# A change to a kernel

A Trainium2 kernel in Tile. Each change is traced through the code before it is run; then its result is given, and at the end why.

## The inputs

From the reference program:

~~~python
D_MODEL = 1024
BATCH = 1
SEQ = 512
DEPTH = 1
DEC_BATCH = 1
DEC_SEQ = 256
PAST_LEN = 128
RWKV_HEADS = 8
RWKV_HEAD_DIM = 64
RWKV_WIDTH = RWKV_HEADS * RWKV_HEAD_DIM
DECAY_LORA = 64
ICLR_LORA = 64
GATE_LORA = 128
RET_HEADS = 4
RET_HEAD_DIM = 128
RET_WIDTH = RET_HEADS * RET_HEAD_DIM
RET_CHUNK = 128
ROPE_BASE = 10000.0
D_FF = 2816
RWKV_COLS = 3 * RWKV_WIDTH + DECAY_LORA + ICLR_LORA + GATE_LORA
RET_COLS = 4 * RET_WIDTH
IN_COLS = RWKV_COLS + RET_COLS + 2 * D_MODEL
ALPHA = (2.0 * DEPTH) ** 0.25
BETA = (8.0 * DEPTH) ** -0.25
LN_EPS = 1e-5
RWKV_GN_EPS = 64e-5
RET_GN_EPS = 1e-6
F32 = jnp.float32
kernel_name = 'hybrid_rwkv7_retention_macaron_encoder'
_first_inputs = setup_inputs
_narrow_inputs = setup_inputs
~~~

The reference program's inputs, by name, type and shape:

~~~text
x_prompt: float32 [1, 512, 1024]
x_sample: float32 [1, 256, 1024]
ffn1_up: float32 [1, 1024, 5632]
ffn1_down: float32 [1, 2816, 1024]
ln1_g: float32 [1, 1024]
ln1_b: float32 [1, 1024]
w_in: float32 [1, 1024, 5888]
shift_prev: float32 [1, 1792]
shift_next: float32 [1, 1792]
rwkv_w0: float32 [1, 2, 512]
rwkv_w2: float32 [1, 2, 64, 512]
rwkv_a0: float32 [1, 2, 512]
rwkv_a2: float32 [1, 2, 64, 512]
rwkv_g2: float32 [1, 128, 512]
rwkv_k_k: float32 [1, 512]
rwkv_k_a: float32 [1, 512]
rwkv_r_k: float32 [1, 8, 64]
rwkv_lnx_g: float32 [1, 512]
rwkv_lnx_b: float32 [1, 512]
w_branch_a: float32 [1, 512, 1024]
w_branch_b: float32 [1, 512, 1024]
w_out: float32 [1, 1024, 1024]
ln2_g: float32 [1, 1024]
ln2_b: float32 [1, 1024]
ffn2_up: float32 [1, 1024, 5632]
ffn2_down: float32 [1, 2816, 1024]
ln3_g: float32 [1, 1024]
ln3_b: float32 [1, 1024]
~~~

## The kernel

This version passes the check below. Parts that the changes do not touch are left out, as marked.

~~~python
from contextlib import ExitStack
import numpy as np
import concourse.bass as bass
import concourse.tile as tile
from concourse import mybir
F32 = mybir.dt.float32
F32R = mybir.dt.float32r
BF16 = mybir.dt.bfloat16
AF = mybir.ActivationFunctionType
ALU = mybir.AluOpType
AX = mybir.AxisListType
PSUM = bass.MemoryType.PSUM
DRAM = bass.MemoryType.DRAM
P = 128
D = 1024
KT = D // P
TP, TS = 512, 256
T = TP + TS
SEGS = ((0, TP), (TP, T))
FF = 2816
NF = FF // P
W = 512
NFT = W // P
NH = 64
C = 64
NC = T // C
RH = 4
ALPHA = 2.0 ** 0.25
LN_EPS = 1e-5
# ... lines 30 to 35 stand in the diff
NV = 112
class Builder:
    def __init__(self, ctx, tc, I, O, dbg=None):
# ... lines 39 to 45 stand in the diff
    def nm(self, s):
        self.n += 1
        return f"{s}{self.n}"
    def psum(self, ctx, **bufs):
        self.pb = bufs
        self.ps = ctx.enter_context(self.tc.tile_pool(name=self.nm("ps"), bufs=1, space=PSUM))
    def pool(self, ctx, name, bufs):
        return ctx.enter_context(self.tc.tile_pool(name=self.nm(name), bufs=bufs))
    def b3(self, s, pool=None):
        return (pool or self.bp).tile([P, T], F32, tag="b3", name=self.nm(s))
    def mmps(self):
        return self.ps.tile([P, T], F32, tag="mm", name=self.nm("mm"), bufs=self.pb["mm"])
    def bank(self, tag="pc"):
        return self.ps.tile([P, 512], F32, tag=tag, name=self.nm(tag), bufs=self.pb[tag])
    def small(self, w, x):
        out = []
        for a, b in SEGS:
            ps = self.bank()[:, :b - a]
            self.nc.tensor.matmul(ps, w, x[:, a:b], start=True, stop=True)
            out.append((a, b, ps))
        return out
    def dump(self, key, ap, dst=None):
        if key in self.dbg:
            self.nc.sync.dma_start(self.dbg[key] if dst is None else dst(self.dbg[key]), ap)
    def load(self, name, shape, pool=None):
        t = (pool or self.const).tile(shape, F32, name=self.nm(name))
        self.nc.sync.dma_start(t, self.I[name])
        return t
    def consts(self):
# ... lines 75 to 77 left out
        for i, v in enumerate((4 * LN_EPS, LN_EPS, 64e-5, 1e-6)):
# ... lines 79 to 83 left out
        self.ident = self.load("ident", [P, P])
        self.bones = self.load("bones", [P, P])
        self.bmean = self.const.tile([P, P], F32, name="bmean")
        nc.scalar.mul(self.bmean, self.bones, 1.0 / NH)
        self.mask = self.load("mask", [P, 1, 2, C])
        self.flip = self.load("flip", [C, C])
        self.vm = self.const.tile([P, 14], F32, name="vm")
        nc.vector.tensor_tensor(out=self.vm, in0=vec[:, V_SP:V_SP + 14], in1=vec[:, V_SN:V_SN + 14], op=ALU.add)
        nc.vector.tensor_scalar(self.vm, self.vm, -1.0, 1.0, ALU.mult, ALU.add)
        self.ka1 = self.const.tile([P, 4], F32, name="ka1")
        nc.vector.tensor_scalar(self.ka1, vec[:, V_KA:V_KA + 4], -1.0, 1.0, ALU.mult, ALU.add)
# ... lines 95 to 98 left out
    def wtile(self, src, dims):
        nc = self.nc
        n = dims[0] * dims[1]
        raw = self.wp.tile([P, D], F32, tag="wr", name=self.nm("wr"))[:, :n]
        hi = self.wp.tile([P, D], F32R, tag="wh", name=self.nm("wh"))[:, :n]
        lo = self.wp.tile([P, D], F32R, tag="wl", name=self.nm("wl"))[:, :n]
        nc.sync.dma_start(raw.rearrange("p (a b) -> p a b", b=dims[1]), src)
        nc.scalar.copy(hi, raw)
        nc.vector.tensor_tensor(out=lo, in0=raw, in1=hi.bitcast(F32), op=ALU.subtract)
        return tuple(t.rearrange("p (a b) -> p a b", b=dims[1]) for t in (hi, lo))
    def split(self, src, hi, lo):
        self.nc.scalar.copy(hi, src)
        self.nc.vector.tensor_tensor(out=lo, in0=src, in1=hi.bitcast(F32), op=ALU.subtract)
    def mm3(self, ps, wt, xs, segs=SEGS):
        wh, wl = wt
        n = len(xs)
        for k, (xh, xl) in enumerate(xs):
            for i, (w, x) in enumerate(((wh, xh), (wh, xl), (wl, xh))):
                for a, b in segs:
                    o = ps[a, b] if isinstance(ps, dict) else ps[:, a:b]
                    self.nc.tensor.matmul(o, w[:, k], x[:, a:b], start=(k == 0 and i == 0),
                                          stop=(k == n - 1 and i == 2))
    def mmf(self, ps, w, x, segs=SEGS):
        for a, b in segs:
            self.nc.tensor.matmul(ps[:, a:b], w, x[:, a:b], start=True, stop=True)
    def proj(self, i):
        ps = self.mmps()
        self.mm3(ps, self.wtile(self.I["w_in"][i], (KT, P)), self.xs)
        return ps
    def xpair(self):
        h = self.xp.tile([P, T], F32R, tag="xh", name=self.nm("xh"))
        l = self.xp.tile([P, T], F32R, tag="xl", name=self.nm("xl"))
        return h, l
    def rsqrt(self, p, eps, o, t):
        nc = self.nc
        nc.scalar.activation(o, p, AF.Ln, bias=eps)
        nc.scalar.activation(o, o, AF.Exp, scale=-0.5)
        nc.vector.tensor_tensor(out=t, in0=o, in1=o, op=ALU.mult)
        nc.vector.scalar_tensor_tensor(out=t, in0=p, scalar=eps, in1=t, op0=ALU.add, op1=ALU.mult)
        nc.vector.scalar_tensor_tensor(out=o, in0=t, scalar=3.0, in1=o, op0=ALU.subtract, op1=ALU.mult)
    def layer_norm(self, pool, z, idx, eps_i, xs, seg, out=None):
        nc = self.nc
        g0 = V_LN[idx]
        a, b = seg
        n = b - a
        t2 = lambda s: pool.tile([P, TP], F32, tag="ln" + s, name=self.nm("ln"))[:, :n]
        acc, rs, tmp = t2("a"), t2("r"), t2("t")
        nc.vector.tensor_tensor(out=acc, in0=z[0][:, a:b], in1=z[1][:, a:b], op=ALU.add)
        for k in range(2, KT):
            nc.vector.tensor_tensor(out=acc, in0=acc, in1=z[k][:, a:b], op=ALU.add)
        mean = self.bank()[:, :n]
        nc.tensor.matmul(mean, self.ones, acc, start=True, stop=True)
        acc2 = t2("a")
        for k in range(KT):
            nc.vector.tensor_tensor(out=z[k][:, a:b], in0=z[k][:, a:b], in1=mean, op=ALU.subtract)
            dst = t2("s") if k else acc2
            nc.scalar.activation(dst, z[k][:, a:b], AF.Square)
            if k:
                nc.vector.tensor_tensor(out=acc2, in0=acc2, in1=dst, op=ALU.add)
        var = self.bank()[:, :n]
        nc.tensor.matmul(var, self.ones, acc2, start=True, stop=True)
        self.rsqrt(var, self.eps[:, eps_i:eps_i + 1], rs, tmp)
        for k in range(KT):
            zk = z[k][:, a:b]
            nc.vector.scalar_tensor_tensor(out=zk, in0=zk, scalar=-0.5, in1=rs, op0=ALU.mult, op1=ALU.mult)
            nc.scalar.activation(zk, zk, AF.Identity, bias=self.vcol(g0 + 8 + k), scale=self.vcol(g0 + k))
            if xs is not None:
                self.split(zk, xs[k][0][:, a:b], xs[k][1][:, a:b])
            if out is not None:
                nc.sync.dma_start(out[:, k, a:b], zk)
    def ffn(self, z, xs, up, down, after):
# ... lines 170 to 174 left out
        with ExitStack() as ctx:
            hp = self.pool(ctx, "hp", 9)
            hs = {}
            def do_up(j):
                pg = self.mmps()
# ... lines 180 to 182 left out
                pu = self.mmps()
                self.mm3(pu, self.wtile(up[j, :, 1], (KT, P)), xs)
                nc.vector.tensor_tensor(out=s, in0=s, in1=pu, op=ALU.mult)
                h = hp.tile([P, T], F32R, tag="hh", name=self.nm("hh"))
                l = hp.tile([P, T], F32R, tag="hl", name=self.nm("hl"))
                self.split(s, h, l)
                hs[j] = (h, l)
            def do_down(ci, segs=SEGS):
                ch = chunks[ci]
                a, b = segs[0][0], segs[-1][1]
                for n in range(KT):
                    ps = self.mmps()
                    self.mm3(ps, self.wtile(down[n, :, ch[0]:ch[-1] + 1], (len(ch), P)), [hs[j] for j in ch], segs)
                    if ci == 0:
                        nc.vector.scalar_tensor_tensor(out=z[n], in0=z[n], scalar=2.0 * ALPHA, in1=ps,
                                                       op0=ALU.mult, op1=ALU.add)
                    else:
                        nc.vector.tensor_tensor(out=z[n][:, a:b], in0=z[n][:, a:b], in1=ps[:, a:b], op=ALU.add)
            for ci, ch in enumerate(chunks):
                for q, j in enumerate(ch):
# ... lines 203 to 205 left out
            for seg in SEGS:
                do_down(len(chunks) - 1, (seg,))
                after(seg)
    def rope(self, ps, hi, lo):
        nc = self.nc
        sw, t = self.b3("sw", self.rb), self.b3("rt", self.rb)
        nc.scalar.copy(sw[0:NH], ps[NH:P])
        nc.scalar.copy(sw[NH:P], ps[0:NH])
        for a, b in SEGS:
            nc.vector.tensor_tensor(out=t[:, a:b], in0=ps[:, a:b], in1=self.cos[:, :b - a], op=ALU.mult)
            nc.vector.tensor_tensor(out=sw[:, a:b], in0=sw[:, a:b], in1=self.sin[:, :b - a], op=ALU.mult)
        nc.vector.tensor_tensor(out=t, in0=t, in1=sw, op=ALU.add)
        self.split(t, hi, lo)
    def ret_pools(self, ctx):
        rp = self.rp = self.pool(ctx, "rp", 1)
        self.rb = self.pool(ctx, "rb", 3)
        self.cos = self.load("cos", [P, TP], rp)
        self.sin = self.load("sin", [P, TP], rp)
    def ret_values(self, hp):
        nc, I, rp = self.nc, self.I, self.rp
# ... lines 226 to 229 left out
        for kh in range(2):
            i = 22 + 2 * hp
            src = I["w_in"][i:i + 2, :, 4 * kh:4 * kh + 4].rearrange("w p k c -> p w k c")
# ... lines 233 to 238 left out
            ws.append((wh, wl))
        for tt in range(6):
            if tt % 3 == 0:
                pv.append(self.mmps())
            dst = pv[tt // 3][:, (tt % 3) * 256:(tt % 3) * 256 + 256]
            ts = slice(tt * P, tt * P + P)
            for k in range(KT):
                xh, xl = self.xs[k]
                wh, wl = ws[k // 4]
                for q, (x, w) in enumerate(((xh, wh), (xh, wl), (xl, wh))):
                    nc.tensor.matmul(dst, x[:, ts], w[:, :, k % 4], start=(k == 0 and q == 0),
                                     stop=(k == KT - 1 and q == 2))
            if tt % 3 < 2:
                continue
            g = tt // 3
            v = self.b3("v", self.rb)
            nc.scalar.copy(v, pv[g])
            mu = rp.tile([P, 6, 1], F32, tag="mu", name=self.nm("mu"))
            v3 = v.rearrange("p (a e) -> p a e", e=P)
            nc.vector.tensor_reduce(out=mu, in_=v3, op=ALU.add, axis=AX.X)
            nc.vector.tensor_scalar(mu, mu, 1.0 / P, None, ALU.mult)
            nc.vector.tensor_tensor(out=v3, in0=v3, in1=mu.to_broadcast([P, 6, P]), op=ALU.subtract)
            sl = slice(3 * g, 3 * g + 3)
            self.split(v.rearrange("p (a e) -> p a e", e=256), vh[:, sl], vl[:, sl])
        self.rv = (vh, vl)
        yield
    def ret_seq(self, yd):
        nc, I, rp = self.nc, self.I, self.rp
        for h in range(RH):
            if h % 2 == 0:
                yield from self.ret_values(h // 2)
            hc = slice(h % 2 * P, h % 2 * P + P)
            vh, vl = (t[:, :, hc] for t in self.rv)
            qk = []
            for part in range(2):
                hi = rp.tile([P, T], F32R, tag=f"qh{part}", name=self.nm("qh"))
                lo = rp.tile([P, T], F32R, tag=f"ql{part}", name=self.nm("ql"))
                self.rope(self.proj(14 + 4 * part + h), hi, lo)
                qk.append((hi, lo))
                yield
            (qh, ql), (kh, kl) = qk
            G = rp.tile([P, RET_W], F32, tag="G", name=self.nm("G"))
            nc.sync.dma_start(G, I["ret"][h])
            sh = rp.tile([P, 5 * TP], F32R, tag="sh", name=self.nm("sh"))
            sl = rp.tile([P, 5 * TP], F32R, tag="sl", name=self.nm("sl"))
            at = lambda a, j, n: slice(4 * a + j * n, 4 * a + j * n + n)
            segs = lambda j: [(a, b) for a, b in SEGS if a + j * P < b]
            for j in range(TP // P):
                sp_ = self.mmps()
                for a, b in segs(j):
                    js = slice(a + j * P, a + j * P + P)
                    for q, (k, x) in enumerate(((kh, qh), (kh, ql), (kl, qh))):
                        nc.tensor.matmul(sp_[:, a:b], k[:, js], x[:, a:b], start=(q == 0), stop=(q == 2))
                s = self.b3("s", self.rb)
                g0 = RET_OFF - j * P
                for a, b in segs(j):
                    nc.vector.tensor_tensor(out=s[:, a:b], in0=sp_[:, a:b], in1=G[:, g0:g0 + b - a], op=ALU.mult)
# ... lines 296 to 302 stand in the diff
            for a, b in SEGS:
                nj = (b - a) // P
                for j in range(nj):
                    for q, (v, x) in enumerate(((vh, sh), (vh, sl), (vl, sh))):
                        nc.tensor.matmul(op[:, a:b], v[:, a // P + j], x[:, at(a, j, b - a)], start=(j == 0 and q == 0),
                                         stop=(j == nj - 1 and q == 2))
            rs, sq = self.b3("ors", self.rb), self.b3("osq", self.rb)
            nc.scalar.activation(sq, op, AF.Square)
            nc.vector.tensor_tensor(out=gs, in0=op, in1=gs, op=ALU.mult)
            for a, b, var in self.small(self.onesd, sq):
                self.rsqrt(var, self.eps[:, 3:4], rs[:, a:b], sq[:, a:b])
            nc.vector.scalar_tensor_tensor(out=rs, in0=gs, scalar=-0.5, in1=rs, op0=ALU.mult, op1=ALU.mult)
            nc.sync.dma_start(yd[h], rs)
            self.dump("yb", rs, lambda d: d[:, h])
            yield
    def shift(self, i, o):
        nc = self.nc
        ps = self.proj(i)
        nc.scalar.activation(o, ps, AF.Copy, scale=self.vm[:, i:i + 1])
        for a, b in SEGS:
            nc.vector.scalar_tensor_tensor(out=o[:, a + 1:b], in0=ps[:, a:b - 1], scalar=self.vcol(V_SP + i),
                                           in1=o[:, a + 1:b], op0=ALU.mult, op1=ALU.add)
            nc.vector.scalar_tensor_tensor(out=o[:, a:b - 1], in0=ps[:, a + 1:b], scalar=self.vcol(V_SN + i),
                                           in1=o[:, a:b - 1], op0=ALU.mult, op1=ALU.add)
        return o
    def prep(self, fill):
        nc = self.nc
        dt = lambda n, w: self.dram.tile([n, P, w], F32, name=self.nm("dd"))
        self.ard, self.kbd, self.vrd, self.ydd = dt(8, 2 * T), dt(8, 2 * T), dt(8, T), dt(8, T)
        self.bvd, self.ggd = dt(4, T), dt(4, T)
        self.pcs = self.const.tile([P, 2 * NFT, NC, 1], F32, name="pcs")
        pp = self.pp
        if True:
            lo = self.load("lora", [P, 2, W], pp)
            g2 = self.load("g2", [P, W], pp)
            self.reset = pp.tile([P, NC, C], BF16, name="reset")
            nc.vector.memset(self.reset, 1.0)
            nc.vector.memset(self.reset[:, :, 0:1], 0.0)
            lt = pp.tile([P, T], F32, name="lt")
            u = self.shift(12, self.t3("t"))
            nc.scalar.activation(lt[0:64], u[0:64], AF.Tanh)
            nc.scalar.copy(lt[64:P], u[64:P])
            sg = self.shift(13, self.t3("r"))
            nc.scalar.activation(sg, sg, AF.Sigmoid)
            for f in range(NFT):
                g = self.t3("e1")
                for a, b, ps in self.small(g2[:, f * P:f * P + P], sg):
                    nc.scalar.copy(g[:, a:b], ps)
                nc.sync.dma_start(self.ggd[f], g)
            for f in range(NFT):
                self.prep_f(f, lt, lo[:, :, f * P:f * P + P], fill)
# ... lines 354 to 360 stand in the diff
        ch = lambda t: t.rearrange("p (c t) -> p c t", t=C)
        k = self.shift(4 + f, self.t3("k"))
        fill()
        kk, t, m = self.t3("kk"), self.t3("t"), self.t3("m")
        nc.scalar.activation(kk, k, AF.Copy, scale=self.vcol(V_KK + f))
        nc.scalar.activation(t, kk, AF.Square)
        for a, b, ss in self.small(self.bones, t):
            nc.vector.tensor_scalar(m[:, a:b], ss, 1e-24, 65536.0, ALU.max, ALU.mult)
        nc.scalar.activation(t, m, AF.Ln)
        nc.scalar.activation(t, t, AF.Exp, scale=-0.5)
# ... lines 371 to 374 left out
        r = self.shift(f, self.t3("r"))
        fill()
        aa = []
        for d in range(2):
            u = 2 * f + d
            rev = (lambda t: t[:, ::-1]) if d else (lambda t: t)
            e2, e1 = self.t3("e2"), self.t3("e1")
            for p, q, zw in self.small(lo[0:64, d], lt[0:64]):
                nc.scalar.activation(e1[:, p:q], zw, AF.Sigmoid, bias=self.vcol(V_W0 + 4 * d + f))
            a = self.t3("a")
            for p, q, za in self.small(lo[64:P, d], lt[64:P]):
                nc.scalar.activation(a[:, p:q], za, AF.Sigmoid, bias=self.vcol(V_A0 + 4 * d + f))
            nc.vector.tensor_tensor_scan(e2, self.reset.rearrange("p c t -> p (c t)"), rev(e1), 0.0, ALU.mult, ALU.add)
            nc.scalar.activation(e1, e2, AF.Exp, scale=-KAPPA)
            nc.scalar.activation(e2, e2, AF.Exp, scale=KAPPA)
            aa.append(a)
            fill()
            ar = pp.tile([P, NC, 2, C], F32, tag="ar", name=self.nm("ar"))
            kb = pp.tile([P, NC, 2, C], F32, tag="kb", name=self.nm("kb"))
            e1c, e2c, kkc = ch(e1), ch(e2), ch(rev(kk))
            nc.scalar.copy(self.pcs[:, u], e1c[:, :, C - 1:C])
            nc.scalar.copy(ar[:, :, 1, 0:1], kkc[:, :, 0:1])
            nc.vector.tensor_tensor(out=ar[:, :, 1, 1:C], in0=kkc[:, :, 1:C], in1=e1c[:, :, 0:C - 1], op=ALU.mult)
            nc.vector.tensor_tensor(out=ar[:, :, 0], in0=ch(rev(r)), in1=e1c, op=ALU.mult)
            kt, bt, ac = kb[:, :, 0], kb[:, :, 1], ch(rev(a))
            nc.scalar.activation(kt, ac, AF.Identity, bias=self.ka1[:, f:f + 1], scale=self.vcol(V_KA + f))
            nc.vector.tensor_tensor(out=kt, in0=kt, in1=ch(rev(k)), op=ALU.mult)
            nc.vector.tensor_tensor(out=kt, in0=kt, in1=e2c, op=ALU.mult)
            nc.vector.tensor_tensor(out=bt, in0=ac, in1=kkc, op=ALU.mult)
            nc.vector.scalar_tensor_tensor(out=bt, in0=bt, scalar=-1.0, in1=e2c, op0=ALU.mult, op1=ALU.mult)
            nc.sync.dma_start(self.ard[u], ar.rearrange("p c a t -> p (c a t)"))
            nc.sync.dma_start(self.kbd[u], kb.rearrange("p c a t -> p (c a t)"))
            fill()
        v = self.shift(8 + f, self.t3("v"))
        fill()
        vc = self.t3("vc")
        for a, b, vmean in self.small(self.bmean, v):
# ... lines 412 to 418 stand in the diff
        nc.vector.tensor_tensor(out=q, in0=q, in1=aa[1], op=ALU.add)
        nc.scalar.activation(q, q, AF.Identity, bias=self.ka2[:, f:f + 1], scale=self.vcol(V_KA + f))
        nc.vector.tensor_tensor(out=q, in0=q, in1=k, op=ALU.mult)
        nc.vector.scalar_tensor_tensor(out=q, in0=q, scalar=self.vcol(V_RK + f), in1=r, op0=ALU.mult, op1=ALU.mult)
# ... lines 423 to 544 stand in the diff
            nc.vector.tensor_tensor(out=tv, in0=x[:, 0:t, t:t + 1].to_broadcast([96, t, n]),
# ... lines 546 to 602 stand in the diff
            h = pool.tile([P, T], F32R, tag="yh", name=self.nm("yh"))
            l = pool.tile([P, T], F32R, tag="yl", name=self.nm("yl"))
            self.split(raw, h, l)
            out.append((h, l))
        return out
    def load_b3(self, src):
        t = self.b3("ld")
        self.nc.sync.dma_start(t, src)
        return t
    def finish(self, f):
        nc = self.nc
        y, y1 = self.load_b3(self.ydd[2 * f]), self.load_b3(self.ydd[2 * f + 1])
        bv, g = self.load_b3(self.bvd[f]), self.load_b3(self.ggd[f])
        nc.vector.tensor_tensor(out=y, in0=y, in1=y1, op=ALU.add)
        sq, rs = y1, self.b3("yrs")
# ... lines 618 to 621 left out
        nc.scalar.activation(y, y, AF.Identity, bias=self.vcol(V_LB + f), scale=self.vcol(V_LG + f))
        nc.vector.tensor_tensor(out=y, in0=y, in1=bv, op=ALU.add)
        nc.vector.tensor_tensor(out=y, in0=y, in1=g, op=ALU.mult)
        self.dump("ya", y, lambda dd: dd[:, f])
        return y
    def merge(self, zp, yb, gd):
        nc, I = self.nc, self.I
        with ExitStack() as ctx0:
# ... lines 630 to 636 stand in the diff
                    if part:
                        ys = self.branch((self.finish(f) for f in range(NFT)), yp)
                    else:
                        ys = self.branch((self.load_b3(yb[h]) for h in range(RH)), yp)
                    for n in range(KT):
                        s = self.load_b3(gd[g0 + n])
                        ps = self.mmps()
                        self.mm3(ps, self.wtile(I[w][n], (4, P)), ys)
                        if part:
                            nc.vector.tensor_tensor(out=s, in0=s, in1=ps, op=ALU.mult)
                            nc.vector.tensor_tensor(out=m[n], in0=m[n], in1=s, op=ALU.add)
                            h = mp.tile([P, T], F32R, tag="mh", name=self.nm("mh"))
                            l = mp.tile([P, T], F32R, tag="ml", name=self.nm("ml"))
                            self.split(m[n], h, l)
                            ms.append((h, l))
                            self.dump("mix", m[n], lambda d: d[:, n])
                        else:
                            nc.vector.tensor_tensor(out=m[n], in0=s, in1=ps, op=ALU.mult)
# ... lines 655 to 690 stand in the diff
                self.dump("x2", z[k], lambda d: d[:, k])
            self.bp = self.pool(ctx, "b3", 3)
            lp = self.pool(ctx, "lp", 2)
            self.ffn(z, self.xs, I["f2u"], I["f2d"], lambda seg: self.layer_norm(lp, z, 3, 0, None, seg, O["y"]))
    def first(self, ctx):
        nc, I = self.nc, self.I
        zp = self.pool(ctx, "zp", 8)
        self.bp = self.pool(ctx, "b3", 3)
        lp = self.pool(ctx, "lp", 2)
        z = [self.b3("z", zp) for _ in range(KT)]
        xs = [self.xpair() for _ in range(KT)]
        for a, b in SEGS:
            for k in range(KT):
                nc.sync.dma_start(z[k][:, a:b], I["xT"][:, k, a:b])
                self.split(z[k][:, a:b], xs[k][0][:, a:b], xs[k][1][:, a:b])
        self.consts()
# ... lines 707 to 713 stand in the diff
def tokens_t(a, b):
    x = np.concatenate([a.reshape(TP, D), b.reshape(TS, D)], 0)
    return np.ascontiguousarray(x.T.reshape(KT, P, T).transpose(1, 0, 2))
def host_arrays(inputs):
    g = {k: np.asarray(v) for k, v in inputs.items()}
    A = {}
    A["xT"] = tokens_t(g["x_prompt"], g["x_sample"])
    for n, (u, d) in (("1", ("ffn1_up", "ffn1_down")), ("2", ("ffn2_up", "ffn2_down"))):
        A[f"f{n}u"] = g[u][0].reshape(KT, P, 2, NF, P).transpose(3, 1, 2, 0, 4)
        A[f"f{n}d"] = g[d][0].reshape(NF, P, KT, P).transpose(2, 1, 0, 3)
    w_in = g["w_in"][0]
    cols = np.arange(w_in.shape[1])
# ... lines 726 to 730 left out
    A["w_in"] = w_in[:, cols].reshape(KT, P, 46, P).transpose(2, 1, 0, 3)
    A["w_a"] = g["w_branch_a"][0].reshape(4, P, KT, P).transpose(2, 1, 0, 3)
    A["w_b"] = g["w_branch_b"][0].reshape(4, P, KT, P).transpose(2, 1, 0, 3)
    A["w_out"] = g["w_out"][0].reshape(KT, P, KT, P).transpose(2, 1, 0, 3)
# ... lines 735 to 737 left out
    A["vec"] = np.concatenate(rows, 0).T
# ... lines 739 to 741 left out
    A["ident"] = np.eye(P, dtype=f32)
    A["bones"] = np.kron(np.eye(2), np.ones((NH, NH))).astype(f32)
    s = np.arange(C)
    strict = (s[:, None] < s[None, :]).astype(f32)
    incl = (s[:, None] <= s[None, :]).astype(f32)
    A["mask"] = np.tile(np.concatenate([incl, strict], 1), (2, 1)).reshape(P, 1, 2, C)
    A["flip"] = np.ascontiguousarray(np.eye(C, dtype=f32)[::-1])
# ... lines 749 to 755 left out
    return {k: np.ascontiguousarray(v) for k, v in A.items()}
_OUTS = {"y": (P, KT, T)}
def kernel(**inputs):
# ... lines 759 to 763 left out
    I = {k: nc.dram_tensor(f"in_{k}", v.shape, mybir.dt.from_np(v.dtype), kind="ExternalInput").ap()
         for k, v in arrays.items()}
    O = {k: nc.dram_tensor(f"out_{k}", s, F32, kind="ExternalOutput").ap() for k, s in _OUTS.items()}
    with _tile.TileContext(nc) as tc, ExitStack() as ctx:
        Builder(ctx, tc, I, O).build()
    r = _run(nc, [{f"in_{k}": v for k, v in arrays.items()}], core_ids=[0])
    y = r.results[0]["out_y"].transpose(1, 0, 2).reshape(D, T).T
    return (np.ascontiguousarray(y[:TP]).reshape(1, TP, D), np.ascontiguousarray(y[TP:]).reshape(1, TS, D))
~~~

## The check

Each version is built for the chip and then run in the instruction-level simulator with its race detector on. The run must end, and the outputs must be finite and agree with the reference within bounds. A version can fail by a data race, a semaphore race, a deadlock, NaN or inf, wrong values, a read of memory that it has not written, or a refusal by the build. The simulator fills memory that was never written with NaN and refuses most reads of bytes that still belong to an earlier tile. Tile gives a tile its slot at its first write; tiles of one tag take their slots in the order in which the code first writes them, while other ready work may be reordered; a deadlock over slots is found when the kernel is built.

## Change 1, to the kernel above

~~~diff
--- before.py
+++ after.py
@@ -30,6 +30,8 @@
 KAPPA = float(np.exp(-0.5))
 RET_OFF = 384
 RET_W = RET_OFF + TP
+NG = 9
+EARLY = 0
 V_LN = {1: 0, 2: 16, 3: 32}
 V_SP, V_SN, V_W0, V_A0 = 48, 62, 76, 84
 V_KK, V_KA, V_RK, V_LG, V_LB = 92, 96, 100, 104, 108
@@ -39,7 +41,6 @@
         self.tc, self.nc, self.I, self.O, self.dbg = tc, tc.nc, I, O, dbg or {}
         self.const = ctx.enter_context(tc.tile_pool(name="const", bufs=1))
         self.wp = ctx.enter_context(tc.tile_pool(name="wp", bufs=2))
-        self.xp = ctx.enter_context(tc.tile_pool(name="xp", bufs=8))
         self.dram = ctx.enter_context(tc.tile_pool(name="dr", bufs=1, space=DRAM))
         self.bp = None
         self.n = 0
@@ -296,7 +297,7 @@
                 for a, b in segs(j):
                     sj = at(a, j, b - a)
                     self.split(s[:, a:b], sh[:, sj], sl[:, sj])
-                yield
+                yield True
             gs = self.b3("gs", self.rb)
             nc.scalar.activation(gs, self.proj(26 + h), AF.Silu)
             op = self.mmps()
@@ -354,7 +355,7 @@
             while fill():
                 pass
     def t3(self, tag):
-        bufs = {"k": 2, "r": 2, "e1": 2, "a": 3, "vc": 2}.get(tag, 1)
+        bufs = {"k": 2, "r": 2, "e1": 2, "a": 3}.get(tag, 1)
         return self.pp.tile([P, T], F32, tag=tag, name=self.nm(tag), bufs=bufs)
     def prep_f(self, f, lt, lo, fill):
         nc, pp = self.nc, self.pp
@@ -412,7 +413,7 @@
             nc.vector.tensor_tensor(out=vc[:, a:b], in0=v[:, a:b], in1=vmean, op=ALU.subtract)
         nc.sync.dma_start(self.vrd[2 * f], vc)
         fill()
-        vr = self.t3("vc")
+        vr = self.t3("m")
         nc.scalar.copy(vr, vc[:, ::-1])
         nc.sync.dma_start(self.vrd[2 * f + 1], vr)
         q = aa[0]
@@ -423,122 +424,105 @@
         for a, b, bon in self.small(self.bones, q):
             nc.vector.tensor_tensor(out=v[:, a:b], in0=v[:, a:b], in1=bon, op=ALU.mult)
         nc.sync.dma_start(self.bvd[f], v)
-    def gate(self, i, gd):
-        t = self.sp.tile([P, T], F32, tag="gt", name=self.nm("gt"))
-        wt = self.wtile(self.I["w_in"][30 + i], (KT, P))
-        ps = {(a, b): self.bank("m1")[:, :b - a] for a, b in SEGS}
-        self.mm3(ps, wt, self.xs)
-        for (a, b), p in ps.items():
-            self.nc.scalar.activation(t[:, a:b], p, AF.Sigmoid)
+    def gate(self, i, gd, pool, ps):
+        t = self.b3("gt", pool)
+        self.mm3(ps, self.wtile(self.I["w_in"][30 + i], (KT, P)), self.xs)
+        for a, b in SEGS:
+            self.nc.scalar.activation(t[:, a:b], ps[a, b], AF.Sigmoid)
         self.nc.sync.dma_start(gd[i], t)
-    def scan(self, gd):
-        nc = self.nc
+    def segbanks(self, tag):
+        return {(a, b): self.bank(tag)[:, :b - a] for a, b in SEGS}
+    def fillers(self, yb, gd, gates):
+        for score in self.ret_seq(yb):
+            yield
+            if score and gates:
+                t = self.mmps()
+                self.gate(gates.pop(0), gd, self.gp, {(a, b): t[:, a:b] for a, b in SEGS})
+                yield
+    def scan(self, gates, gd):
         with ExitStack() as ctx:
-            self.sp = sp = self.pool(ctx, "sp", 2)
-            self.sbd = {}
-            for d in range(2):
-                for q in range(2):
-                    t = sp.tile([P, P], F32, name=self.nm("sbd"), bufs=1)
-                    nc.gpsimd.memset(t, 0.0)
-                    self.sbd[d, q] = t
+            self.sp = self.pool(ctx, "sp", NG)
             for f in range(NFT):
                 self.pair(f)
-            for i in range(2 * KT):
-                self.gate(i, gd)
+            gp = self.pool(ctx, "gp", 1)
+            for i in gates:
+                self.gate(i, gd, gp, self.segbanks("m1"))
     def pair(self, f):
-        sp = self.sp
-        us = [self.load_unit(2 * f)]
-        self.scores(*us[0])
-        self.outer(*us[0])
-        us.append(self.load_unit(2 * f + 1))
-        self.scores(*us[1])
-        x = self.invert_load([t[3] for t in us])
-        self.outer(*us[1])
-        self.invert(x)
+        nc, sp = self.nc, self.sp
+        gs = []
+        d1 = self.dram.tile([2, 2, 24, 32, 32], F32, name=self.nm("d1"))
         for d in range(2):
-            self.join(d, us[d][3])
+            for g in range(3):
+                ar, kb, vr, sc, vu = self.load_group(2 * f + d, g)
+                self.scores(ar, kb, sc)
+                for i, blk in enumerate(self.diag(sc)):
+                    nc.sync.dma_start(d1[d, i, 8 * g:8 * g + 8].rearrange("b r c -> r b c"), blk)
+                self.outer(kb, vr, sc, vu)
+                gs.append((ar, sc, vu))
+        d2 = self.invert(d1)
+        for d in range(2):
+            for g in range(3):
+                sc = gs[3 * d + g][1]
+                for i, blk in enumerate(self.diag(sc)):
+                    nc.sync.dma_start(blk, d2[d, i, 8 * g:8 * g + 8].rearrange("b r c -> r b c"))
+                self.join(sc)
+        yt = [sp.tile([P, T], F32, tag="yt", name=self.nm("yt"), bufs=2) for _ in range(2)]
+        S = {}
         for i in range(8):
             for d in range(2):
-                ar, _, _, sc, vu = us[d]
                 for q in range(2):
                     c0, n = ((4, 8), (0, 4))[q] if d else ((0, 8), (8, 4))[q]
                     if i < n:
-                        self.step(d, q, i, c0 + i, i == n - 1, ar, sc, vu, self.pcs[:, 2 * f + d])
+                        c = c0 + i
+                        S[d, q] = self.step(d, q, c % 4, S.get((d, q)), i == n - 1, *gs[3 * d + c // 4],
+                                            self.pcs[:, 2 * f + d, c], yt[d], T - C - c * C if d else c * C)
         for d in range(2):
-            ar = us[d][0]
-            yt = sp.tile([P, T], F32, tag="yt", name=self.nm("yt"), bufs=1)
-            for a, b in SEGS:
-                py = self.bank(f"st{d}")[:, :b - a]
-                for c in range(a // C, b // C):
-                    cd = NC - 1 - c if d else c
-                    self.nc.tensor.transpose(py[:, c * C - a:c * C + C - a],
-                                             ar[0:64, cd].rearrange("p a t -> p (a t)"),
-                                             self.flip if d else self.ident[0:64, 0:64])
-                self.nc.scalar.copy(yt[:, a:b], py)
-            self.nc.sync.dma_start(self.ydd[2 * f + d], yt)
-    def load_unit(self, u):
+            nc.sync.dma_start(self.ydd[2 * f + d], yt[d])
+    def load_group(self, u, g):
         nc, sp = self.nc, self.sp
-        ar = sp.tile([P, NC, 2, C], F32, tag="ar", name=self.nm("ar"), bufs=3)
-        kb = sp.tile([P, NC, 2, C], F32, tag="kb", name=self.nm("kb"), bufs=1)
-        vr = sp.tile([P, T], F32, tag="vr", name=self.nm("vr"), bufs=1)
-        nc.sync.dma_start(kb.rearrange("p c a t -> p (c a t)"), self.kbd[u])
-        nc.sync.dma_start(ar.rearrange("p c a t -> p (c a t)"), self.ard[u])
-        nc.sync.dma_start(vr, self.vrd[u])
-        sc = sp.tile([P, NC, 2, 3, C], F32, tag="sc", name=self.nm("sc"), bufs=3)
-        vu = sp.tile([P, NC, 2, C], F32, tag="vu", name=self.nm("vu"), bufs=3)
-        return ar, kb, vr, sc, vu
-    def scores(self, ar, kb, vr, sc, vu):
+        tt = lambda tag, sh, **k: sp.tile([P] + sh, F32, tag=tag, name=self.nm(tag), **k)
+        ar, kb, vr = tt("ar", [4, 2, C]), tt("kb", [4, 2, C], bufs=3), tt("vr", [4 * C], bufs=3)
+        n = 8 * C
+        nc.sync.dma_start(kb.rearrange("p c a t -> p (c a t)"), self.kbd[u, :, n * g:n * g + n])
+        nc.sync.dma_start(ar.rearrange("p c a t -> p (c a t)"), self.ard[u, :, n * g:n * g + n])
+        nc.sync.dma_start(vr, self.vrd[u, :, n // 2 * g:n // 2 * (g + 1)])
+        return ar, kb, vr, tt("sc", [4, 2, 3, C]), tt("vu", [4, 2, C])
+    def scores(self, ar, kb, sc):
         nc = self.nc
         flat = lambda t: t.rearrange("p a t -> p (a t)")
-        for g in range(3):
-            cs = slice(4 * g, 4 * g + 4)
-            pb = [self.bank().rearrange("p (c a s) -> p c a s", a=2, s=C) for _ in range(2)]
-            for i in range(4):
-                c = 4 * g + i
-                for h in range(2):
-                    hs = slice(64 * h, 64 * h + 64)
-                    nc.tensor.matmul(flat(pb[h][:, i]), flat(kb[hs, c]), flat(ar[hs, c]), start=True, stop=True)
+        for h in range(2):
+            pb = self.bank().rearrange("p (c a s) -> p c a s", a=2, s=C)
+            hs = slice(64 * h, 64 * h + 64)
+            for c in range(4):
+                nc.tensor.matmul(flat(pb[:, c]), flat(kb[hs, c]), flat(ar[hs, c]), start=True, stop=True)
+            nc.vector.tensor_tensor(out=sc[:, :, h, 0:3:2], in0=pb, in1=self.mask.to_broadcast([P, 4, 2, C]),
+                                    op=ALU.mult)
+    def diag(self, sc):
+        return [sc[64 + 32 * i:96 + 32 * i, :, :, 2, 32 * i:32 * i + 32].rearrange("p c h t -> p (c h) t")
+                for i in range(2)]
+    def outer(self, kb, vr, sc, vu):
+        nc = self.nc
+        flat = lambda t: t.rearrange("p a t -> p (a t)")
+        pt = self.bank().rearrange("p (c h s) -> p c h s", h=2, s=C)
+        for c in range(4):
+            nc.tensor.transpose(flat(pt[:, c]), flat(kb[:, c]), self.ident)
+        nc.scalar.copy(sc[:, :, :, 1], pt)
+        pt = self.bank().rearrange("p (c s) -> p c s", s=P)
+        for i in range(2):
+            nc.tensor.transpose(pt[:, i], vr[:, P * i:P * i + P], self.ident)
+        for e in range(2):
+            nc.scalar.copy(vu[0:64, e::2].rearrange("p c h t -> p c (h t)"), pt[64 * e:64 * e + 64, 0:2])
+        pw = self.bank().rearrange("p (c h s) -> p c h s", h=2, s=C)
+        for c in range(4):
             for h in range(2):
-                nc.vector.tensor_tensor(out=sc[:, cs, h, 0:3:2], in0=pb[h], in1=self.mask.to_broadcast([P, 4, 2, C]),
-                                        op=ALU.mult)
-    def outer(self, ar, kb, vr, sc, vu):
-        nc = self.nc
-        flat = lambda t: t.rearrange("p a t -> p (a t)")
-        for g in range(3):
-            cs = slice(4 * g, 4 * g + 4)
-            pt = self.bank().rearrange("p (c h s) -> p c h s", h=2, s=C)
-            for i in range(4):
-                nc.tensor.transpose(flat(pt[:, i]), flat(kb[:, 4 * g + i]), self.ident)
-            nc.scalar.copy(sc[:, cs, :, 1], pt)
-            pt = self.bank().rearrange("p (c s) -> p c s", s=P)
-            for i in range(2):
-                c0 = (4 * g + 2 * i) * C
-                nc.tensor.transpose(pt[:, i], vr[:, c0:c0 + P], self.ident)
-            for e in range(2):
-                nc.scalar.copy(vu[0:64, 4 * g + e:4 * g + 4:2].rearrange("p c h t -> p c (h t)"),
-                               pt[64 * e:64 * e + 64, 0:2])
-            pw = self.bank().rearrange("p (c h s) -> p c h s", h=2, s=C)
-            for i in range(4):
-                c = 4 * g + i
-                for h in range(2):
-                    nc.tensor.matmul(pw[64:P, i, h], sc[0:64, c, h, 2], vu[0:64, c, h], start=True, stop=True)
-            nc.scalar.copy(vu[64:P, cs], pw[64:P])
-    def invert_load(self, scs):
+                nc.tensor.matmul(pw[64:P, c, h], sc[0:64, c, h, 2], vu[0:64, c, h], start=True, stop=True)
+        nc.scalar.copy(vu[64:P], pw[64:P])
+    def invert(self, d1):
         nc, sp = self.nc, self.sp
-        d1 = self.dram.tile([2, 2, 24, 32, 32], F32, name=self.nm("d1"))
-        x = sp.tile([96, 32, 32], F32, tag="x", name=self.nm("x"), bufs=1)
-        blk = [[sc[64 + 32 * i:96 + 32 * i, :, :, 2, 32 * i:32 * i + 32].rearrange("p c h t -> p (c h) t")
-                for i in range(2)] for sc in scs]
-        for u in range(2):
-            for i in range(2):
-                nc.sync.dma_start(d1[u, i].rearrange("b r c -> r b c"), blk[u][i])
+        d2 = self.dram.tile([2, 2, 24, 32, 32], F32, name=self.nm("d2"))
+        x, xt = (sp.tile([96, 32, 32], F32, tag=t, name=self.nm(t), bufs=1) for t in ("x", "xo"))
+        tm = sp.tile([96, 240], F32, tag="xt", name=self.nm("xt"), bufs=1)
         nc.sync.dma_start(x, d1.rearrange("u i b r c -> (u i b) r c"))
-        return x, blk
-    def invert(self, xb):
-        nc, sp = self.nc, self.sp
-        x, blk = xb
-        d2 = self.dram.tile([2, 2, 24, 32, 32], F32, name=self.nm("d2"))
-        tm = sp.tile([96, 240], F32, tag="xt", name=self.nm("xt"), bufs=1)
         for t in range(30, 0, -1):
             n = 31 - t
             tv = tm[:, :t * n].rearrange("p (a b) -> p a b", b=n)
@@ -546,57 +530,58 @@
                                     in1=x[:, t:t + 1, t + 1:].to_broadcast([96, t, n]), op=ALU.mult)
             nc.vector.tensor_tensor(out=x[:, 0:t, t + 1:], in0=x[:, 0:t, t + 1:], in1=tv, op=ALU.add)
         nc.vector.memset(x.rearrange("p a b -> p (a b)")[:, ::33], 1.0)
-        nc.sync.dma_start(d2.rearrange("u i b r c -> (u i b) r c"), x)
-        for u in range(2):
-            for i in range(2):
-                nc.sync.dma_start(blk[u][i], d2[u, i].rearrange("b r c -> r b c"))
-    def join(self, d, sc):
+        nc.scalar.copy(xt.rearrange("p a b -> p b a"), x)
+        nc.sync.dma_start(d2.rearrange("u i b r c -> (u i b) r c"), xt)
+        return d2
+    def join(self, sc):
         nc, sp = self.nc, self.sp
-        xt = sp.tile([P, 24, 32], F32, tag="xtr", name=self.nm("xtr"), bufs=1)
-        sc2 = sc.rearrange("p c h a t -> p (c h) a t")[:, :, 2]
-        nc.vector.transpose(out=xt[64:96], in_=sc2[64:96, :, 0:32])
-        for lo, hi in ((0, 16), (16, 24)):
-            pq = self.bank(f"st{d}").rearrange("p (b s) -> p b s", s=32)
-            for b in range(lo, hi):
-                nc.tensor.matmul(pq[96:P, b - lo], sc2[64:96, b, 32:64], xt[64:96, b], start=True, stop=True)
-            nc.vector.tensor_copy(xt[96:P, lo:hi], pq[96:P, :hi - lo])
-            pq = self.bank(f"st{d}").rearrange("p (b s) -> p b s", s=32)
-            for b in range(lo, hi):
-                nc.tensor.matmul(pq[64:96, b - lo], xt[96:P, b], sc2[96:P, b, 32:64], start=True, stop=True)
-            nc.vector.tensor_copy(sc2[64:96, lo:hi, 32:64], pq[64:96, :hi - lo])
-    def step(self, d, s, i, c, last, ar, sc, vu, pc):
+        a = sc.rearrange("p c h a t -> p (c h) a t")
+        inv, rk = a[:, :, 2], a[:, :, 0:2]
+        xr = sp.tile([P, 2, 8, 32], F32, tag="xr", name=self.nm("xr"), bufs=2)
+        x2, m1 = xr[96:P, 0], xr[96:P, 1]
+        nc.vector.transpose(out=x2, in_=inv[96:P, :, 32:64])
+        pq = self.bank("jn").rearrange("p (a b s) -> p a b s", b=8, s=32)[96:P]
+        for b in range(8):
+            nc.tensor.matmul(pq[:, 0, b], inv[64:96, b, 32:64], inv[64:96, b, 0:32], start=True, stop=True)
+        nc.vector.tensor_copy(m1, pq[:, 0])
+        nc.gpsimd.memset(inv[64:96, :, 32:64], 0.0)
+        for b in range(8):
+            nc.tensor.matmul(pq[:, 1, b], x2[:, b], m1[:, b], start=True, stop=True)
+        nc.vector.tensor_copy(inv[96:P, :, 0:32], pq[:, 1])
+        for e in range(2):
+            pg = self.bank("jn").rearrange("p (b a s) -> p b a s", a=2, s=C)[64:P]
+            for b in range(4):
+                nc.tensor.matmul(pg[:, b], inv[64:P, 4 * e + b], rk[64:P, 4 * e + b], start=True, stop=True)
+            nc.scalar.copy(rk[64:P, 4 * e:4 * e + 4], pg)
+    def step(self, d, q, c, S, last, ar, sc, vu, pc, yt, y0):
         nc, sp = self.nc, self.sp
-        flat = lambda t: t.rearrange("p a t -> p (a t)")
-        y = flat(ar[0:64, c])
-        S = self.sbd[d, s]
         st = self.bank(f"st{d}")
-        pw, pu, ps = st[:, 0:128], st[64:P, 128:256], st[:, 256:384]
-        w = vu[64:P, c]
-        if i:
-            nc.tensor.matmul(pw, flat(ar[:, c]), S, start=True, stop=True)
-            wt = sp.tile([P, 2, C], F32, tag=f"wt{d}{s}", name=self.nm("wt"), bufs=1)
-            nc.vector.tensor_tensor(out=flat(wt[64:P]), in0=pw[64:P], in1=flat(w), op=ALU.add)
-            nc.scalar.copy(y, pw[0:64])
-            w = wt[64:P]
-            sd = sp.tile([P, P], F32, tag=f"sd{d}{s}", name=self.nm("sd"), bufs=1)
-            nc.scalar.activation(sd, S, AF.Copy, scale=pc[:, c])
+        pw, ps = st[:, 0:C], st[:, C:2 * C]
+        hs = [slice(64 * h, 64 * h + 64) for h in range(2)]
+        if S is not None:
+            for h in range(2):
+                nc.tensor.matmul(pw[hs[h]], ar[hs[h], c, 1], S[hs[h]], start=True, stop=True)
+            for h in range(2):
+                w = vu[64:P, c, h]
+                nc.vector.tensor_tensor(out=w, in0=pw[hs[h]], in1=w, op=ALU.add)
+        new = None
+        if not last:
+            new = sp.tile([P, C], F32, tag=f"S{d}{q}", name=self.nm("S"), bufs=2)
+            for h in range(2):
+                nc.tensor.matmul(ps[hs[h]], sc[:, c, h, 1], vu[:, c, h], start=True, stop=True)
+            if S is None:
+                nc.vector.tensor_scalar(new, ps, pc, None, ALU.mult)
+            else:
+                sd = sp.tile([P, C], F32, tag=f"sd{d}{q}", name=self.nm("sd"), bufs=1)
+                nc.scalar.activation(sd, S, AF.Copy, scale=pc)
+                nc.vector.scalar_tensor_tensor(out=new, in0=ps, scalar=pc, in1=sd, op0=ALU.mult, op1=ALU.add)
+        py = self.bank("yy")[:, :C]
         for h in range(2):
-            nc.tensor.matmul(pu[:, 64 * h:64 * h + 64], sc[64:P, c, h, 2], w[:, h], start=True, stop=True)
-        nc.vector.tensor_copy(flat(vu[64:P, c]), pu)
-        for h in range(2):
-            nc.tensor.matmul(ps[:, 64 * h:64 * h + 64], flat(sc[:, c, h, 0:2]), vu[:, c, h], start=True, stop=True)
-        if not last:
-            for h in range(2):
-                hs = slice(64 * h, 64 * h + 64)
-                if i:
-                    nc.vector.scalar_tensor_tensor(out=S[hs, hs], in0=ps[64:P, hs], scalar=pc[hs, c],
-                                                   in1=sd[hs, hs], op0=ALU.mult, op1=ALU.add)
-                else:
-                    nc.vector.tensor_scalar(S[hs, hs], ps[64:P, hs], pc[hs, c], None, ALU.mult)
-        if i:
-            nc.vector.tensor_tensor(out=y, in0=ps[0:64], in1=y, op=ALU.add)
-        else:
-            nc.scalar.copy(y, ps[0:64])
+            if S is not None:
+                nc.tensor.matmul(py[hs[h]], S[hs[h]], ar[hs[h], c, 0], start=True, stop=False)
+            nc.tensor.matmul(py[hs[h]], vu[:, c, h], sc[:, c, h, 0], start=S is None, stop=True)
+        nc.scalar.copy(yt[:, y0:y0 + C], py[:, ::-1] if d else py)
+        return new
     def branch(self, raws, pool):
         out = []
         for raw in raws:
@@ -630,7 +615,7 @@
             mp = self.pool(ctx0, "mp", 8)
             ms = []
             with ExitStack() as ctx:
-                self.bp = self.pool(ctx, "b3", 11)
+                self.bp = self.pool(ctx, "b3", 8)
                 yp = self.pool(ctx, "yp", 4)
                 m = [self.b3("m", zp) for _ in range(KT)]
                 for part, (w, g0) in enumerate((("w_b", KT), ("w_a", 0))):
@@ -655,36 +640,42 @@
             lp = self.pool(ctx0, "lp", 2)
             z = [self.b3("z", zp) for _ in range(KT)]
             for n in range(KT):
-                h, l = self.xs[n]
-                nc.scalar.mul(z[n], h.bitcast(F32), ALPHA)
-                nc.vector.scalar_tensor_tensor(out=z[n], in0=l.bitcast(F32), scalar=ALPHA, in1=z[n], op0=ALU.mult, op1=ALU.add)
+                nc.sync.dma_start(z[n], self.x1d[:, n])
             self.xs = [self.xpair() for _ in range(KT)]
             for seg in SEGS:
                 a, b = seg
                 for n in range(KT):
                     ps = self.mmps()
                     self.mm3(ps, self.wtile(I["w_out"][n], (KT, P)), ms, (seg,))
-                    nc.vector.tensor_tensor(out=z[n][:, a:b], in0=z[n][:, a:b], in1=ps[:, a:b], op=ALU.add)
+                    nc.vector.scalar_tensor_tensor(out=z[n][:, a:b], in0=z[n][:, a:b], scalar=ALPHA, in1=ps[:, a:b],
+                                                   op0=ALU.mult, op1=ALU.add)
                 self.layer_norm(lp, z, 2, 1, self.xs, seg)
         return z
     def build(self, stages=9):
         nc, I, O = self.nc, self.I, self.O
         yb = self.dram.tile([4, P, T], F32, name="ybd")
         gd = self.dram.tile([2 * KT, P, T], F32, name="gd")
+        self.x1d = self.dram.tile([P, KT, T], F32, name="x1d")
+        with ExitStack() as cx:
+            self.xp = self.pool(cx, "xp", 8)
+            with ExitStack() as ctx:
+                self.psum(ctx, mm=3, pc=2)
+                self.first(ctx)
+            gates = list(range(2 * KT))
+            with ExitStack() as ctx:
+                self.psum(ctx, mm=3, pc=2)
+                self.pp = self.pool(ctx, "pp", 1)
+                self.gp = self.pool(ctx, "gp", 1)
+                self.ret_pools(ctx)
+                early = [gates.pop(0) for _ in range(EARLY)]
+                seq = self.fillers(yb, gd, early)
+                self.prep(lambda: next(seq, 0) is None)
+            with ExitStack() as ctx:
+                self.psum(ctx, m1=2, pc=2, jn=1, st0=1, st1=1, yy=1)
+                self.scan(gates, gd)
         with ExitStack() as ctx:
             self.psum(ctx, mm=3, pc=2)
-            self.first(ctx)
-        with ExitStack() as ctx:
-            self.psum(ctx, mm=3, pc=2)
-            self.pp = self.pool(ctx, "pp", 1)
-            self.ret_pools(ctx)
-            seq = self.ret_seq(yb)
-            self.prep(lambda: next(seq, 0) is None)
-        with ExitStack() as ctx:
-            self.psum(ctx, m1=2, pc=2, st0=2, st1=2)
-            self.scan(gd)
-        with ExitStack() as ctx:
-            self.psum(ctx, mm=3, pc=2)
+            self.xp = self.pool(ctx, "xp", 8)
             zp = self.pool(ctx, "zp", 8)
             z = self.merge(zp, yb, gd)
             for k in range(KT):
@@ -707,7 +698,7 @@
         def after(seg):
             if seg[0] == 0:
                 self.xs = [self.xpair() for _ in range(KT)]
-            self.layer_norm(lp, z, 1, 0, self.xs, seg)
+            self.layer_norm(lp, z, 1, 0, self.xs, seg, self.x1d)
         self.ffn(z, xs, I["f1u"], I["f1d"], after)
         for k in range(KT):
             self.dump("x1", z[k], lambda d: d[:, k])
~~~

### Trace

1. The hunks in order.
- `NG = 9`, `EARLY = 0` are new constants.
- `xp` leaves `__init__`; it is opened twice in `build`.
- `yield True` marks score steps.
- Tag "vc" drops to 1 buf; `vr` moves to tag "m".
- `gate` takes its pool and PSUM dict; `segbanks` and `fillers` are new.
- `scan`: pool `sp` has bufs 9, `sbd` is gone, `gp` is new.
- `pair`, `load_group`, `scores`, `diag`, `outer` work on groups of 4 chunks; tags ar, sc, vu have 9 bufs, kb and vr 3.
- `invert` adds the transposed copy "xo"; `join` is rewritten on tag "jn".
- `step` is rewritten: state [P, C], banks `st{d}` and "yy".
- Merge: b3 goes 11 to 8, `z` is loaded from `x1d`, ALPHA moves to the add.
- `build`: PSUM m1=2, pc=2, jn, st0, st1, yy =1; `layer_norm` stores `x1d`.

2. Prep tags. `vc` has one tile per `prep_f`, released after the DMA and the reversed copy. `vr` takes "m" (1 buf) after the earlier `m`. Lines 371 to 374 are left out; of the printed lines the last reader of `m` is the `Ln`, long before `vr`. With `EARLY = 0`, `early` is empty, so `fillers` yields None as before and `self.gp` is never used.

3. Space in scan, bytes per partition. xp: 16 × 3072 = 49152. wp: 3 × 2 × 4096 = 24576. ar 9 × 2048, sc 9 × 6144, vu 9 × 2048 = 92160. kb 6144, vr 3072, x and xo 8192, xt 960, xr 4096, yt 6144, S 8 × 256, sd 4 × 256, gp 3072: 34752. The total is about 200640 plus const of roughly 4.2 KiB, near 205000, against about 208 KiB = 212992. The margin is a little under 8 KiB. PSUM: 2+2+1+1+1+1 = 8 banks.

4. Slots. Each pair needs 6 live ar, sc, vu of 9. The next pair's groups 4 to 6 wait for releases that depend only on this pair's steps. kb and vr are released by `scores` and `outer` of their own group. Each `S{d}{q}` has the old and the new tile live, 2 bufs. No cycle forms. Merge at b3=8: `finish` holds y, y1, bv, g, rs = 5, and `y` is freed by `split` in `branch`.

5. `x1d`. `layer_norm` writes `out[:, k, a:b]` for both segments and all k. `z = ALPHA*z + ps` per segment equals the old `ALPHA*(h+l) + ps`. `merge` no longer reads the old `self.xs`, whose pool is closed.

6. Indices. `load_group` takes 512 columns of kbd/ard per g (1536 in all) and 256 of vrd. For d=0: q=0 gives c 0..7, q=1 gives 8..11. For d=1: q=0 gives 4..11, q=1 gives 0..3. Group is `c // 4`, local chunk `c % 4`. For d=1, c=0 gives y0=704 and c=11 gives y0=0; all 12 chunks of `yt` are written. `d1` slices 8g..8g+8 fill 24 blocks for each d and i.

7. `scores`: does reordering the h loop collide? h=0 uses row tile 0:64 and h=1 row tile 64:128, each in its own `self.bank()` tile, both 2-buf "pc". Slot reuse passes through the vector read. All three `a` planes of `sc` are written (0 and 2 by the mask product, 1 by `outer`).

8. Algebra of `join`. The block A = `sc[64:P,..,2]` is strict upper, indexed [s, t]. After `invert`, diagonal blocks hold X1ᵀ and X2ᵀ. `x2` = X2. `m1` = A12ᵀ X1ᵀ. `pq[:, 1]` = X2ᵀ A12ᵀ X1ᵀ = (X1 A12 X2)ᵀ, which belongs at `inv[96:P, :, 0:32]`. The upper block is zeroed after its read. So `inv` = Xᵀ, and `pg` = X · rk. In `step`, u = Xᵀ w, so Bᵀu = (X B)ᵀ w, which is what the folded planes 0 and 1 give. The values agree with the old scheme. `outer` reads only `sc[0:64,..,2]` and writes plane 1 before `join`.

9. PSUM in `join`. `pq[:, 0]` is written by row tile 64:96 and `pq[:, 1]` by row tile 96:128, same bank and quadrant 3. Can they overlap? The second set reads `m1`, which `tensor_copy(m1, pq[:, 0])` writes after all eight first matmuls, so a semaphore chain separates them. All groups are single matmuls; clearing bits leaves data.

10. `step`, bank `st{d}`, trip i=1. `pw[0:64]` comes from row tile 0:64, `pw[64:128]` from row tile 64:128. They share a bank but write quadrants 0-1 and 2-3. The Trainium skill, "PSUM — Partial Sum Buffer", measures the collision for different row tiles into one bank × quadrant, while quoting that different row tiles cannot use one bank at once. This is a suspicion at bank granularity only. The `ps` matmuls read `vu`, which the vector adds write after reading `pw`, so they are ordered. The add has `in0` in PSUM at partition 0 and `in1` in SBUF at 64: one SBUF input, legal.

11. `step`, bank "yy", first trip with S (i=1, d=0, q=0, c=1). The order is:
- h=0: `matmul(py[0:64], S[0:64], ar[0:64, c, 0], start=True)`, K=64, rows 0:64.
- h=0: `matmul(py[0:64], vu[:, c, 0], sc[:, c, 0, 0])`, K=128, rows 0:128, same elements.
- h=1: `matmul(py[64:128], S[64:128], ar[64:128, c, 0])`, rows 64:128.
- h=1: the K=128 matmul into `py[64:128]`.

Written bits: each group's start clears only its own quadrants, and h=0 is complete before h=1 starts, so the sums are right.

12. Can the two matmuls of one group write together? For h=0 the tile at rows 0:64 and the tile at rows 0:128 both start at row 0 and overlap in array rows. For h=1 the tile starts at row 64 with size 64, followed with no wait by the tile at row 0 with size 128, into the same bank, quadrants 2-3. They are different row tiles by position. They share array rows 64:128, however. The Trainium skill, "TensorE: Matmul & The Clock Gate", states that a weight load overlaps running matmuls when row groups differ or the background buffer is used, and that matmuls start and end in program order. The measured collision concerns row tiles of one tiling mode; these two differ in mode. Between two TensorE instructions Tile gives queue order only, so no semaphore closes this.

13. Disjoint row tiles back to back in one bank: the `pw` pair of step 10 is exactly that, rows 0:64 then 64:128, one tiling mode, one PSUM tile, no wait. The old `step` had no such pair: it used the block-diagonal S with K=128, and `scores` gave each row tile its own bank. The new pair also uses different column tiles (0 and 64), so its partitions are disjoint. The quoted vendor rule is nevertheless per bank: different row tiles may not access one bank together, and software must synchronise them. Nothing does here.

14. Weighing. Space, slots, first writes and algebra close. What stays open is unsynchronised TensorE writes from different row tiles into one PSUM tile: `pw[hs[h]]` in `st{d}` and `py[hs[h]]` in "yy", met at i=1 of pair 0 on every schedule. The `pw` pair breaks the per-bank rule though not the per-quadrant measurement; the h=1 `py` pair shares bank and quadrant across modes. The forecast is a PSUM bank conflict reported as a data race; a pass is the next likeliest outcome if conflicts are judged per quadrant and mode.

Verdict before the run: it fails with a data race (chance of passing: 40 in 100).

### Result

The version passed the check.

## Why change 1 passed

A near version failed with a data race:

~~~text
PsumBankConflict: PSUM bank conflict (core 0): PE WRITE(st0942_7666) and the earlier PE WRITE(st0942_7666) both use PSUM bank 3, partitions 64-95, and nothing orders them: the earlier instruction is PE instruction #5492 and engine PE is only synchronized with PE instructions through #5488. PSUM collision: two Tensor Engine matmuls from different row tiles (stationary operands at SBUF partitions 0 and 64, tiling mode 64x64) write the same PSUM bank quadrant (partitions 64-127 and 64-127) without ordering. The PE array runs different row tiles of one tiling mode concurrently; on trn2 this is NRT error 1004 (PSUM_COLLISION) at 4 or more fp32 columns per matmul and silently wrong sums at 1-2 col [cut]
~~~

From that version to this one:

~~~diff
--- before.py
+++ after.py
@@ -557,10 +557,12 @@
         nc, sp = self.nc, self.sp
         st = self.bank(f"st{d}")
-        pw, ps = st[64:P, 0:128].rearrange("p (h t) -> p h t", h=2), st[:, 128:192]
+        pw, ps = st[:, 0:C], st[:, C:2 * C]
         hs = [slice(64 * h, 64 * h + 64) for h in range(2)]
         if S is not None:
             for h in range(2):
-                nc.tensor.matmul(pw[:, h], ar[hs[h], c, 1], S[hs[h]], start=True, stop=True)
-            nc.vector.tensor_tensor(out=vu[64:P, c], in0=pw, in1=vu[64:P, c], op=ALU.add)
+                nc.tensor.matmul(pw[hs[h]], ar[hs[h], c, 1], S[hs[h]], start=True, stop=True)
+            for h in range(2):
+                w = vu[64:P, c, h]
+                nc.vector.tensor_tensor(out=w, in0=pw[hs[h]], in1=w, op=ALU.add)
         new = None
         if not last:
~~~

The riskiest place is the `pw` pair in `step`: two K=64 matmuls from row tiles 0 and 64, back to back in bank `st{d}` with no wait. The output slice keeps it right. `nc.tensor.matmul(pw[hs[h]], ar[hs[h], c, 1], S[hs[h]], ...)` sends h=0 to partitions 0-63 and h=1 to partitions 64-127, so no quadrant is shared.

The near version had `pw = st[64:P, 0:128]` and wrote `pw[:, h]`, so both heads went to partitions 64-127 and differed only in columns. The message matches this: tile `st0942_7666`, stationary operands at partitions 0 and 64, mode 64x64, "partitions 64-127 and 64-127".

The deciding rule comes from the message: different row tiles of one tiling mode must not write one bank quadrant unordered. The Trainium skill, "PSUM — Partial Sum Buffer", measures the same condition. It also quotes a wider vendor rule that bars different row tiles from a whole bank, while the message names only a shared quadrant. The `pw` pair meets the narrow rule only. On a chip it is not run, and the pass does not settle it.

In "yy", the two writes into `py[hs[h]]` use K=64 and K=128, likely different tiling modes, and the two K=64 writes go to disjoint quadrants.

The trace in hindsight. Step 14 went wrong in its weighing. Step 10 had the closing fact, "They share a bank but write quadrants 0-1 and 2-3", and step 13 added "its partitions are disjoint". Step 13 then countered both with "The quoted vendor rule is nevertheless per bank", which reports the page correctly; step 14 ranked that rule above the measured condition and forecast a conflict, and the check reported none for this pair. The measured condition is bank × quadrant within one tiling mode, and `pw[hs[h]]` with `hs` = 0:64 and 64:128 does not meet it.

Step 12 noted of the `py` pair "these two differ in mode" and that they share rows 64:128, yet step 14 kept it as a fault. Both suspects stand in the passing version and neither was reported.

One small correction: step 10's "`in0` in PSUM at partition 0" holds for h=0 only; for h=1 it starts at 64. The space total of 200640 bytes, the indices and the algebra recount correctly.

To carry over. When a change puts matmuls from different row tiles into one PSUM tile with no wait, list each one's tiling mode and output partitions. The measured collision needs the same mode and a shared 32-partition quadrant of one bank; different columns of that quadrant within the bank give no protection.
